# A change to a kernel

A Trainium2 kernel in Tile for eight cores. Each change is traced through the code before it is run; then its result is given, and at the end why.

## The inputs

From the reference program:

~~~python
D_MODEL = 1024
BATCH = 1
SEQ = 1024
DEPTH = 1
A_WIDTH = D_MODEL // 2
A_HEAD = 64
A_HEADS = A_WIDTH // A_HEAD
A_DECAY_RANK = 64
A_ICLR_RANK = 64
A_GATE_RANK = 128
GN_EPS = 64e-5
B_WIDTH = D_MODEL // 2
B_BLOCKS = 8
B_BLOCK = B_WIDTH // B_BLOCKS
CONV_WIDTH = 4
LRU_C = 8.0
IN_COLS = 3 * A_WIDTH + 2 * B_WIDTH + 2 * D_MODEL
N_GROUPS = 4
EXPERTS_PER_GROUP = 8
N_EXPERTS = N_GROUPS * EXPERTS_PER_GROUP
TOP_K = 2
D_EXPERT = 256
EPS = 1e-6
kernel_name = 'hybrid_rwkv7_rglru_hmoe_adaln'
~~~

The reference program's inputs, by name, type and shape, before any split over the cores:

~~~text
x: bfloat16 [1, 1024, 1024]
c: bfloat16 [1, 1024]
w_ada: bfloat16 [1, 1024, 6144]
b_ada: bfloat16 [1, 6144]
g_mix: bfloat16 [1, 1024]
w_in: bfloat16 [1, 1024, 4608]
mu_rkv: bfloat16 [1, 1536]
mu_wag: bfloat16 [1, 3, 1024]
w0: bfloat16 [1, 512]
w1: bfloat16 [1, 1024, 64]
w2: bfloat16 [1, 64, 512]
a0: bfloat16 [1, 512]
a1: bfloat16 [1, 1024, 64]
a2: bfloat16 [1, 64, 512]
g1: bfloat16 [1, 1024, 128]
g2: bfloat16 [1, 128, 512]
k_k: bfloat16 [1, 512]
k_a: bfloat16 [1, 512]
r_k: bfloat16 [1, 8, 64]
lnx_g: bfloat16 [1, 512]
lnx_b: bfloat16 [1, 512]
conv_w: bfloat16 [1, 4, 1, 512]
conv_b: bfloat16 [1, 512]
w_rgate: bfloat16 [1, 8, 64, 64]
b_rgate: bfloat16 [1, 512]
w_igate: bfloat16 [1, 8, 64, 64]
b_igate: bfloat16 [1, 512]
lam: bfloat16 [1, 512]
p_a: bfloat16 [1, 512, 1024]
p_b: bfloat16 [1, 512, 1024]
w_out: bfloat16 [1, 1024, 1024]
g_ffn: bfloat16 [1, 1024]
w_rg: bfloat16 [1, 1024, 4]
b_rg: bfloat16 [1, 4]
w_re: bfloat16 [1, 1024, 32]
b_re: bfloat16 [1, 32]
w1e: bfloat16 [1, 32, 1024, 256]
w3e: bfloat16 [1, 32, 1024, 256]
w2e: bfloat16 [1, 32, 256, 1024]
g_final: bfloat16 [1024]
w_ada_f: bfloat16 [1024, 2048]
b_ada_f: bfloat16 [2048]
~~~

## The kernel

This version passes the check below. Parts that the changes do not touch are left out, as marked.

~~~python
import math
from concourse import mybir
import concourse.bass as bass
from concourse.libnrt import PhysicalAddress
from concourse.replica_groups import get_dma_mask_from_physical, logical_to_physical_core_id
from concourse.kernels.custom_comms.mesh import tile_mesh_alltoall_device, tile_mesh_allgather_device
A = mybir.AluOpType
F = mybir.ActivationFunctionType
BF = mybir.dt.bfloat16
F32 = mybir.dt.float32
I32 = mybir.dt.int32
U32 = mybir.dt.uint32
ALLC = ("core_a", "core_b", "hbm")
G8 = [list(range(8))]
CW = 0.5 * math.exp(-0.5)
OFFS = {'Aak': 0,
 'Arb': 159776,
 'Ark': 161824,
 'Bt': 170016,
 'FT': 184352,
 'Gs': 143360,
 'H8': 88576,
 'Kt': 172064,
 'Lh': 32768,
 'M': 141312,
 'N': 141312,
 'No32': 145408,
 'No64': 147456,
 'Nt': 143360,
 'Pa': 192544,
 'Pb': 163872,
 'Pi': 63584,
 'Pm': 149504,
 'Psi': 145408,
 'Q0': 192544,
 'Q1': 196640,
 'Q2': 163872,
 'Qt0': 194592,
 'Qt1': 198688,
 'Qt2': 143360,
 'R': 28736,
 'Ro': 30816,
 'Sc': 61536,
 'St': 81920,
 'T1': 163872,
 'T1t': 165920,
 'T2': 200736,
 'T3': 165920,
 'T4': 186400,
 'T5': 194592,
 'T5t': 196640,
 'T6t': 165920,
 'Tt2': 141312,
 'Tt3': 184352,
 'Tt4': 188448,
 'Vt': 167968,
 'W': 86528,
 'X': 137216,
 'Y': 151584,
 'Y0': 157728,
 'ar': 133120,
 'av': 186400,
 'b16': 135168,
 'b1hl': 129184,
 'b2row': 36864,
 'b32': 135424,
 'bb': 18464,
 'bias': 211104,
 'blk': 207008,
 'bon': 133120,
 'bq': 188448,
 'brf': 210336,
 'brt': 18464,
 'bt0': 54112,
 'bt1': 54624,
 'bt_': 20512,
 'btmp': 28992,
 'bu0': 54368,
 'bu1': 54880,
 'c4': 44032,
 'ca': 37216,
 'cen': 208032,
 'chl': 174112,
 'csum': 38912,
 'cur': 45088,
 'cv': 210752,
 'cwa': 43008,
 'cws': 50240,
 'cwt': 44288,
 'cwv': 44160,
 'cx': 31808,
 'dg': 76896,
 'dl': 16416,
 'eg': 36864,
 'eid': 38912,
 'eidi': 50304,
 'eps': 211072,
 'ev': 16384,
 'fo0': 38912,
 'fo1': 39936,
 'fs': 102400,
 'fsq': 30720,
 'g1row': 133120,
 'g2row': 32768,
 'g2s': 135808,
 'gat': 153632,
 'gb': 151584,
 'gbn': 141312,
 'gbs': 33184,
 'gc': 36960,
 'ge': 36864,
 'gf': 33152,
 'gg': 135168,
 'gl': 155680,
 'gq': 32896,
 'h2b': 40960,
 'h2t': 32768,
 'hb': 202784,
 'heT0': 49152,
 'heT1': 49664,
 'hhl': 129024,
 'hin': 211200,
 'ho': 24608,
 'id2': 209376,
 'idb': 208864,
 'idf': 206496,
 'idx': 50176,
 'io11': 210944,
 'io128': 207520,
 'io20': 210848,
 'j128': 210496,
 'jofs': 211168,
 'k2': 155680,
 'kf': 16416,
 'kkn': 57440,
 'kt_': 16416,
 'la': 30784,
 'lane': 35968,
 'lg': 16416,
 'lm': 44032,
 'lnb': 143360,
 'lnk': 55392,
 'lp': 57440,
 'lt': 40960,
 'lv': 86016,
 'lw': 53344,
 'lwF': 53344,
 'm01': 133120,
 'm018': 210624,
 'm1g': 55136,
 'm1s': 53600,
 'm1t': 53632,
 'm2g': 210144,
 'm2s': 65536,
 'm2t': 4096,
 'm4': 44288,
 'mNb': 137984,
 'mT32': 138496,
 'mT64': 138752,
 'mTR': 137216,
 'mTb': 138240,
 'mg': 81920,
 'mhalf': 129088,
 'mhl': 90112,
 'minc': 137728,
 'mix': 122880,
 'mk': 126976,
 'mlow': 53600,
 'mod1': 129024,
 'mod2': 143872,
 'mt': 143360,
 'mup': 53856,
 'nid': 81024,
 'oh': 32768,
 'onesb': 209632,
 'onesf': 205984,
 'pab': 32768,
 'rbias': 126976,
 'rcv': 0,
 'rkk': 163872,
 'rs0': 129216,
 'rstd': 129248,
 'rt': 44416,
 'rv': 34816,
 's1': 129152,
 's2row': 38912,
 'sc_': 32768,
 'sdat': 35712,
 'sfrow': 36864,
 'sge': 32896,
 'sh01': 126976,
 'sh10': 83968,
 'shrow': 34816,
 'slot': 33024,
 'sq2': 98304,
 'sqd': 122880,
 'sqk': 53344,
 'sqs': 118784,
 'ss': 129120,
 'ssum': 35712,
 'sv': 2048,
 't8': 44480,
 'ta': 59488,
 'tg': 114688,
 'th0': 47104,
 'th1': 48128,
 'th_c': 37184,
 'thr': 211136,
 'ti': 184352,
 'tile_f': 36000,
 'tl': 31872,
 'tmq0': 61536,
 'tmq1': 16416,
 'tmq2': 2048,
 'toh': 35520,
 'tr': 0,
 'ustr': 209888,
 'v1a': 53344,
 'v1b': 209120,
 'v1t': 208544,
 'v1u': 88064,
 'v2': 81792,
 'v2d': 28736,
 'vals': 35904,
 'vc': 36896,
 'vct': 37152,
 'vid': 211008,
 'w13': 0,
 'w2a': 65536,
 'w2s': 135680,
 'wa1': 32800,
 'wa2': 32800,
 'wgc0': 81920,
 'wgc1': 90112,
 'wgc2': 98304,
 'wgc3': 106496,
 'whi': 66656,
 'win': 61536,
 'wl': 114688,
 'wlo': 71776,
 'wout': 49152,
 'wrf': 204832,
 'wrg': 81536,
 'wrs': 141312,
 'wrt': 22560,
 'x1T': 32768,
 'x1t': 94208,
 'xT': 0,
 'x_sb': 16416,
 'xc': 59488,
 'xc2': 24608,
 'xch': 26656,
 'xg0': 174112,
 'xg1': 176160,
 'xg2': 178208,
 'xg3': 180256,
 'xg4': 182304,
 'xgT0': 38912,
 'xgT1': 40960,
 'xm0': 20512,
 'xm1': 76896,
 'xm2': 114688,
 'xo': 28736,
 'xown': 190496,
 'ya': 88064,
 'yb': 159776,
 'yc': 81920,
 'yrv': 122880,
 'ysd': 137216,
 'ysq': 161824,
 'yt0': 43008,
 'yt1': 45056,
 'zer': 157728}
def input_shard_spec():
    c1 = (None, ALLC)
    return {
        "w0": c1, "a0": c1, "k_k": c1, "k_a": c1, "r_k": (None, ALLC, None), "lnx_g": c1, "lnx_b": c1,
        "conv_w": (None, None, None, ALLC), "conv_b": c1, "b_rgate": c1, "b_igate": c1, "lam": c1,
        "w2": (None, None, ALLC), "a2": (None, None, ALLC), "g2": (None, None, ALLC),
        "w_rgate": (None, ALLC, None, None), "w_igate": (None, ALLC, None, None),
    }
def kernel(tc, ins, outs):
    nc = tc.nc
    V, S, PE, PL, SY = nc.vector, nc.scalar, nc.tensor, nc.gpsimd, nc.sync
    pid = nc.partition_id()
    ins = {k: v[:] for k, v in ins.items()}
    outs = [o[:] for o in outs]
    with tc.sbuf_pool(name="sb", bufs=1) as sb, tc.psum_pool(name="ps", bufs=8) as pp:
        def T(name, shape, dt=F32):
            return sb.tile(shape, dt, name=name, tag=name, offset=OFFS[name])
        ps_n = [0]
        def PS(dt=F32):
            ps_n[0] += 1
            return pp.tile([128, 512 if dt == F32 else 1024], dt, name="ps%d" % ps_n[0], tag="ps")
        H = [slice(0, 64), slice(64, 128)]
        mm = PE.matmul
        with tc.manual_schedule():
            row = lambda ap: ap.flatten().rearrange("(r c) -> r c", c=128)
            off = {}
            def vec_tile(name, src, eng):
                o = 0
                t = T(name, [sum(k for _, k in src), 128], BF)
                for n, k in src:
                    off[n] = (name, o)
                    eng.dma_start(out=t[o:o + k, :], in_=row(ins[n]))
                    o += k
                return t
            vc = vec_tile("vc", [("c", 8)], SY)
            wa1 = T("wa1", [128, 8, 256], BF)
            wada = ins["w_ada"][0].rearrange("(k p) c -> p k c", p=128)
            S.dma_start(out=wa1[:], in_=wada[:, :, bass.ds(pid * 256, 256)])
            x_sb = T("x_sb", [128, 8, 1024], BF)
            def xload(i):
                SY.dma_start(out=x_sb[:, 2 * i:2 * i + 2, :], in_=ins["x"][0, i * 256:(i + 1) * 256, :].rearrange("(a p) d -> p a d", p=128))
            xload(0)
            v1a = vec_tile("v1a", [("g_mix", 8), ("b_ada", 48), ("mu_wag", 24)], SY)
            xload(1)
            m1s = T("m1s", [128, 2])
# ... lines 319 to 321 left out
            def late_loads():
                gate = nc.dram_tensor("gate_m1", [128, 2], F32)
                SY.dma_start(out=gate[:], in_=m1s[:])
                for q in (0, 1):
                    SY.dma_start(out=win[:, :, q, :], in_=wv[:, :, bass.ds(pid * 64 + 512 * q, 64)])
                xload(2)
                xload(3)
                for n, lo, hi in (("w1", 0, 64), ("a1", 64, 128), ("g1", 128, 256)):
                    SY.dma_start(out=wl[:, :, lo:hi], in_=ins[n][0].rearrange("(k p) c -> p k c", p=128))
                for q in (3, 2, 4):
                    SY.dma_start(out=win[:, :, q, :], in_=wv[:, :, bass.ds(pid * 64 + 512 * q, 64)])
            onesf = T("onesf", [128, 128])
            PL.memset(onesf[:], 1.0)
            idf = T("idf", [128, 128])
            PL.affine_select(idf[:], onesf[:], [[-1, 128]], A.is_equal, 0.0, base=0, channel_multiplier=1)
            mhalf = T("mhalf", [128, 8])
            V.memset(mhalf[:], -0.5)
            eps = T("eps", [128, 4])
            V.memset(eps[:, 0:1], 1e-12)
# ... lines 341 to 350 left out
            V.tensor_copy(idb[:], idf[:])
            mk = T("mk", [128, 1024], BF)
            PL.memset(mk[:], 1.0)
            PL.memset(mk[:, 0:1], 0.0)
            pv = PS(BF)
            PE.transpose(pv[:, 0:8], vc[:], idb[0:8, 0:8])
            vct = T("vct", [128, 8])
            V.tensor_copy(vct[:], pv[:, 0:8])
            VCA = lambda n, lo, hi: (v1t if off[n][0] == "v1a" else v1u)[:, off[n][1] + lo:off[n][1] + hi]
            VC = lambda n, j=0: VCA(n, 8 * j, 8 * j + 8)
            th_c = T("th_c", [128, 8])
            S.activation(th_c[:], vct[:], F.Tanh, scale=0.5)
            ca = T("ca", [128, 8])
            V.scalar_tensor_tensor(ca[:], th_c[:], 1.0, vct[:], A.add, A.mult)
            V.tensor_scalar(ca[:], ca[:], 0.5, None, A.mult)
            chl = T("chl", [128, 8, 2], BF)
            V.tensor_copy(chl[:, :, 0], ca[:])
            V.tensor_tensor(chl[:, :, 1], ca[:], chl[:, :, 0], A.subtract)
            def xtrans(i):
                pt = PS(BF)
                for k in range(8):
                    PE.transpose(pt[:, k * 128:(k + 1) * 128], x_sb[:, i, k * 128:(k + 1) * 128], idb[:])
                V.tensor_copy(xT[:, :, 1 + i * 128:1 + (i + 1) * 128], pt[:].rearrange("p (k c) -> p k c", k=8))
            ss = T("ss", [128, 8])
            sqs = T("sqs", [128, 1024])
            sqd = T("sqd", [128, 1024])
            def xsq(i, eng):
                if eng is S:
                    S.activation(sqs[:], x_sb[:, i, :], F.Square, accum_out=ss[:, i:i + 1])
                else:
                    V.scalar_tensor_tensor(sqd[:], x_sb[:, i, :], 1.0, x_sb[:, i, :], A.mult, A.mult, accum_out=ss[:, i:i + 1])
            xsq(0, S)
            xsq(1, S)
# ... lines 384 to 393 left out
            m1g = T("m1g", [128, 8, 2])
            tile_mesh_allgather_device(tc, m1g[:], m1s[:], "R P F -> S P R F", replica_groups=G8)
            late_loads()
            v2 = T("v2", [18, 64], BF)
# ... lines 398 to 410 left out
            for h in H:
                SY.dma_start(out=wrg[h, 0, :], in_=ins["w_rgate"][0, 0])
                SY.dma_start(out=wrg[h, 1, :], in_=ins["w_igate"][0, 0])
            w2s = T("w2s", [128, 64], BF)
            SY.dma_start(out=w2s[0:64, :], in_=ins["w2"][0])
            SY.dma_start(out=w2s[64:128, :], in_=ins["a2"][0])
            g2s = T("g2s", [128, 64], BF)
            SY.dma_start(out=g2s[:], in_=ins["g2"][0])
            v1b = vec_tile("v1b", [("g_ffn", 8), ("g_final", 8), ("b_ada_f", 16)], SY)
            wgc = [T("wgc%d" % b, [128, 8, 512], BF) for b in range(4)]
# ... lines 421 to 429 left out
            mup = T("mup", [128, 64])
            minc = T("minc", [128, 64])
            for h in range(2):
                PL.affine_select(mlow[H[h], :], onesf[H[h], 0:64], [[-1, 64]], A.is_gt, 0.0, base=0, channel_multiplier=1)
                PL.affine_select(mup[H[h], :], onesf[H[h], 0:64], [[1, 64]], A.is_gt, 0.0, base=0, channel_multiplier=-1)
                PL.affine_select(minc[H[h], :], onesf[H[h], 0:64], [[1, 64]], A.is_ge, 0.0, base=0, channel_multiplier=-1)
            b16 = T("b16", [128, 4, 16])
            b32 = T("b32", [128, 2, 32])
            for h in range(2):
                t1 = T("bt%d" % h, [128, 4, 16])
                PL.affine_select(t1[H[h], :, :], onesf[H[h], 0:64].rearrange("p (a b) -> p a b", a=4), [[-16, 4], [0, 16]], A.is_ge, 0.0, base=0, channel_multiplier=1)
                PL.affine_select(b16[H[h], :, :], t1[H[h], :, :], [[16, 4], [0, 16]], A.is_ge, 0.0, base=15, channel_multiplier=-1)
                t2 = T("bu%d" % h, [128, 2, 32])
                PL.affine_select(t2[H[h], :, :], onesf[H[h], 0:64].rearrange("p (a b) -> p a b", a=2), [[-32, 2], [0, 32]], A.is_ge, 0.0, base=0, channel_multiplier=1)
                PL.affine_select(b32[H[h], :, :], t2[H[h], :, :], [[32, 2], [0, 32]], A.is_ge, 0.0, base=31, channel_multiplier=-1)
            b16f = b16[:].rearrange("p a b -> p (a b)")
            b32f = b32[:].rearrange("p a b -> p (a b)")
            mNb = T("mNb", [128, 64])
            mTb = T("mTb", [128, 64])
            mT32 = T("mT32", [128, 64])
            mT64 = T("mT64", [128, 64])
            mTR = T("mTR", [128, 2, 64])
            m01 = T("m01", [128, 8, 64])
            PL.memset(m01[:], 1.0)
            PL.memset(m01[:, :, 0:1], 0.0)
            pv1 = PS(BF)
            PE.transpose(pv1[:, 0:80], v1a[:], idb[0:80, 0:80])
# ... lines 457 to 462 left out
            V.tensor_copy(id2[64:128, :], idf[64:128, 64:128])
            V.scalar_tensor_tensor(mNb[:], mlow[:], -1.0, b16f, A.mult, A.mult)
            V.scalar_tensor_tensor(mTb[:], mup[:], -1.0, b16f, A.mult, A.mult)
            V.scalar_tensor_tensor(mT32[:], mup[:], -1.0, b32f, A.mult, A.mult)
            V.scalar_tensor_tensor(mT64[:], mup[:], -1.0, mT32[:], A.mult, A.subtract)
            V.tensor_tensor(mT32[:], mT32[:], mTb[:], A.subtract)
            V.tensor_scalar(mTR[:, 0, :], mup[:], -1.0, None, A.mult)
            V.tensor_copy(mTR[:, 1, :], minc[:])
            mod1 = T("mod1", [128, 16])
            V.tensor_tensor(mod1[:], m1g[:].rearrange("p r f -> p (r f)"), VCA("b_ada", 0, 16), A.add)
            b1 = mod1[:, 0:8]
            s1 = T("s1", [128, 8])
            V.scalar_tensor_tensor(s1[:], mod1[:, 8:16], 1.0, VC("g_mix"), A.add, A.mult)
            b1hl = T("b1hl", [128, 8, 2], BF)
            V.tensor_copy(b1hl[:, :, 0], b1)
            V.tensor_tensor(b1hl[:, :, 1], b1, b1hl[:, :, 0], A.subtract)
            whi = T("whi", [128, 8, 320], BF)
            wlo = T("wlo", [128, 8, 320], BF)
            def wscale(k, lo, hi):
                wk = win[:, k, lo:hi, :].rearrange("p q c -> p (q c)")
                S.activation(whi[:, k, lo * 64:hi * 64], wk, F.Copy, scale=s1[:, k:k + 1])
                V.scalar_tensor_tensor(wlo[:, k, lo * 64:hi * 64], wk, s1[:, k:k + 1], whi[:, k, lo * 64:hi * 64], A.mult, A.subtract)
            for k in range(4):
                wscale(k, 0, 2)
# ... lines 487 to 490 left out
            def project(q):
                pq = PS()
                n = 0
                for k in range(8):
                    for w in (whi, wlo):
                        for h in range(2):
                            mm(pq[H[h], :], w[:, k, q * 64:(q + 1) * 64], xT[:, k, 1 + h * 512:1 + (h + 1) * 512], start=n == 0, stop=n == 15)
                        n += 1
                return pq
            def evict(q, pq):
                V.tensor_tensor(cur[:, q, 4:516], pq[:], R[:], A.mult)
                S.activation(cur[:, q, 4:516], cur[:, q, 4:516], F.Identity, bias=bias[:, q:q + 1])
                V.tensor_copy(cur[64:128, q, 0:4], cur[0:64, q, 512:516])
# ... lines 504 to 507 left out
            xsq(7, V)
            lwF = T("lwF", [128, 8, 256])
            PL.tensor_copy(lwF[:, :, 0:128], wl[:, :, 0:128])
            PL.tensor_copy(lwF[:, :, 128:256], wl[:, :, 128:256])
            rs0 = T("rs0", [128, 8])
            V.tensor_scalar(rs0[:], ss[:], 1.0 / 1024, 1e-6, A.mult, A.add)
            rstd = T("rstd", [128, 8])
            PL.tensor_tensor(rstd[:], rs0[:], mhalf[:], A.pow)
            for k in range(8):
                wscale(k, 2, 5)
            for i in range(8):
                if i % 2:
                    S.activation(dg[:, 1 + i * 128:1 + (i + 1) * 128], idf[:], F.Copy, scale=rstd[:, i:i + 1])
                else:
                    V.tensor_scalar(dg[:, 1 + i * 128:1 + (i + 1) * 128], idf[:], rstd[:, i:i + 1], None, A.mult)
            pR = PS()
            for i in range(8):
                mm(pR[H[i // 4], (i % 4) * 128:(i % 4 + 1) * 128], onesf[:, 0:64], dg[:, 1 + i * 128:1 + (i + 1) * 128], start=True, stop=True)
            pRo = PS()
            mm(pRo[:, 0:129], onesf[:], dg[:, bass.ds(pid * 128, 129)], start=True, stop=True)
            pq0 = project(0)
            xo = T("xo", [128, 8, 129], BF)
            V.tensor_copy(xo[:], xT[:, :, bass.ds(pid * 128, 129)])
            Ro = T("Ro", [128, 129])
            V.tensor_copy(Ro[:], pRo[:, 0:129])
            ho = T("ho", [128, 8, 129])
            V.tensor_tensor(ho[:], xo[:], Ro[:].unsqueeze(1).to_broadcast([128, 8, 129]), A.mult)
            for k in range(8):
                if k % 2:
                    S.activation(ho[:, k, :], ho[:, k, :], F.Identity, scale=s1[:, k:k + 1], bias=mod1[:, k:k + 1])
                else:
                    V.tensor_scalar(ho[:, k, :], ho[:, k, :], s1[:, k:k + 1], mod1[:, k:k + 1], A.mult, A.add)
            V.tensor_tensor(ho[:, :, 0], ho[:, :, 0], mk[:, bass.ds(pid * 128, 1)].to_broadcast([128, 8]), A.mult)
            dl = T("dl", [128, 8, 128])
            V.tensor_tensor(dl[:], ho[:, :, 0:128], ho[:, :, 1:129], A.subtract)
            xm = [T("xm%d" % j, [128, 8, 128]) for j in range(3)]
            for k in range(8):
                for j in range(2):
                    V.scalar_tensor_tensor(xm[j][:, k, :], dl[:, k, :], VC("mu_wag", j)[:, k:k + 1], ho[:, k, 1:129], A.mult, A.add)
            PL.tensor_tensor(xm[2][:], dl[:], VC("mu_wag", 2).unsqueeze(2).to_broadcast([128, 8, 128]), A.mult)
            PL.tensor_tensor(xm[2][:], xm[2][:], ho[:, :, 1:129], A.add)
            pb = PS()
            for q in range(5):
                for h in range(2):
                    for k in range(8):
                        mm(pb[H[h], 2 * q:2 * q + 2], win[:, k, q, :], b1hl[:, k, :], start=k == 0, stop=k == 7)
            bt = T("btmp", [128, 10])
            V.tensor_copy(bt[:], pb[:, 0:10])
            bias = T("bias", [128, 5])
            bv = bt[:].rearrange("p (a b) -> p a b", b=2)
            V.tensor_tensor(bias[:], bv[:, :, 0], bv[:, :, 1], A.add)
            v2d = T("v2d", [18, 128], BF)
            V.tensor_copy(v2d[:, 0:64], v2[:])
            V.tensor_copy(v2d[:, 64:128], v2[:])
            pv2 = PS(BF)
            PE.transpose(pv2[:, 0:18], v2d[:], idb[0:18, 0:18])
            cv = T("cv", [128, 18])
            V.tensor_copy(cv[:], pv2[:, 0:18])
            CV = lambda n, j=0: cv[:, c2[n] + j:c2[n] + j + 1]
            cx = T("cx", [128, 16])
            V.tensor_scalar(cx[:, 0:3], cv[:, c2["mu"]:c2["mu"] + 3], -1.0, 1.0, A.mult, A.add)
            V.tensor_scalar(cx[:, 3:5], cv[:, c2["w0"]:c2["w0"] + 2], 0.5, None, A.mult)
            V.tensor_scalar(cx[:, 5:6], CV("k_a"), 0.5, None, A.mult)
            V.tensor_scalar(cx[:, 6:7], CV("k_a"), -0.5, 1.0, A.mult, A.add)
            V.tensor_scalar(cx[:, 7:9], cv[:, c2["b_rgate"]:c2["b_rgate"] + 2], 0.5, None, A.mult)
            tl = T("tl", [128, 4])
            V.tensor_scalar(tl[:, 3:4], CV("lam"), -1.0, 0.0, A.mult, A.max)
            R = T("R", [128, 512])
            V.tensor_copy(R[:], pR[:])
            pL = PS()
            for k in range(8):
                for j in range(2):
                    mm(pL[H[j], 0:128], lwF[:, k, H[j]], xm[j][:, k, :], start=k == 0, stop=k == 7)
            for k in range(8):
                mm(pL[:, 128:256], lwF[:, k, 128:256], xm[2][:, k, :], start=k == 0, stop=k == 7)
            pq3 = project(3)
            mix = T("mix", [128, 3, 512])
            rr_, kk_, vv_ = mix[:, 0, :], mix[:, 1, :], mix[:, 2, :]
            def mixq(q):
                tmq = T("tmq%d" % q, [128, 512])
                S.activation(tmq[:], cur[:, q, 4:516], F.Copy, scale=cx[:, q:q + 1])
                V.scalar_tensor_tensor(mix[:, q, :], cur[:, q, 3:515], CV("mu", q), tmq[:], A.mult, A.add)
            evict(1, pq1)
            evict(0, pq0)
            mixq(1)
            mixq(0)
            la = T("la", [128, 2, 128])
            S.activation(la[0:64, 0, :], pL[0:64, 0:128], F.Tanh)
            V.tensor_copy(la[64:128, 0, :], pL[64:128, 0:128])
            S.activation(la[:, 1, :], pL[:, 128:256], F.Tanh, scale=0.5)
            V.tensor_scalar(la[:, 1, :], la[:, 1, :], 0.5, 0.5, A.mult, A.add)
            lp = T("lp", [128, 2, 2, 128], BF)
            V.tensor_copy(lp[:, 0], la[:])
            V.tensor_tensor(lp[:, 1], la[:], lp[:, 0], A.subtract)
            lg = T("lg", [128, 8, 512], BF)
            tile_mesh_allgather_device(tc, lg[:], lp[:].rearrange("p a b c -> p (a b c)"), "R P F -> S P R F", replica_groups=G8)
            lgv = lg[:].rearrange("p r (a b c) -> p r a b c", a=2, b=2)
            sqk = T("sqk", [128, 512])
            S.activation(sqk[:], kk_, F.Square, scale=CV("k_k"))
            S.activation(tl[:, 0:1], CV("lam"), F.Abs)
            S.preload_act_table_set("natural_log_exp_and_others")
            S.activation(tl[:, 1:2], tl[:, 0:1], F.Exp, scale=-1.0)
            S.activation(tl[:, 2:3], tl[:, 1:2], F.Ln, bias=1.0)
            V.tensor_tensor(cx[:, 9:10], tl[:, 2:3], tl[:, 3:4], A.add)
            V.tensor_scalar(cx[:, 9:10], cx[:, 9:10], 4.0, None, A.mult)
            hhl = T("hhl", [128, 2, 8, 128], BF)
            V.tensor_copy(hhl[:, 0], ho[:, :, 1:129])
            V.tensor_tensor(hhl[:, 1], ho[:, :, 1:129], hhl[:, 0], A.subtract)
            pkk = PS()
            mm(pkk[:], blk[:], sqk[:], start=True, stop=True)
            lnk = T("lnk", [128, 512])
            S.activation(lnk[:], pkk[:], F.Ln, bias=eps[:, 0:1])
            S.activation(lnk[:], lnk[:], F.Exp, scale=-0.5)
            S.preload_act_table_set("exp_and_others")
            kkn = T("kkn", [128, 512])
            V.scalar_tensor_tensor(kkn[:], kk_, CV("k_k"), lnk[:], A.mult, A.mult)
            pq2 = project(2)
            evict(3, pq3)
            xc = T("xc", [128, 512])
            xc2 = T("xc2", [128, 512])
            V.tensor_scalar(xc[:], cur[:, 3, 4:516], CV("conv", 3), CV("conv_b"), A.mult, A.add)
            V.scalar_tensor_tensor(xc2[:], cur[:, 3, 3:515], CV("conv", 2), xc[:], A.mult, A.add)
            V.scalar_tensor_tensor(xc[:], cur[:, 3, 2:514], CV("conv", 1), xc2[:], A.mult, A.add)
            V.scalar_tensor_tensor(xc2[:], cur[:, 3, 1:513], CV("conv", 0), xc[:], A.mult, A.add)
            xch = T("xch", [128, 2, 512], BF)
            S.copy(xch[:, 0, :], xc2[:])
            V.tensor_tensor(xch[:, 1, :], xc2[:], xch[:, 0, :], A.subtract)
            tg = T("tg", [128, 16, 128])
            def gate_units():
                for b in range(4):
                    pgt = PS()
                    for j in range(4):
                        n = 0
                        for k in range(8):
                            for l in range(2):
                                mm(pgt[:, j * 128:(j + 1) * 128], wgc[b][:, k, j * 128:(j + 1) * 128], hhl[:, l, k, :], start=n == 0, stop=n == 15)
                                n += 1
                                if n % 4 == 0:
                                    gdone[b] = (pgt, b * 16 + j * 4 + n // 4)
                                    yield
            gdone = {}
            gu = gate_units()
            def fill(n):
                for _ in range(n):
                    next(gu, None)
            def gate_tanh(b):
                S.activation(tg[:, b * 4:b * 4 + 4, :].rearrange("p a t -> p (a t)"), gdone[b][0][:], F.Tanh, scale=0.5)
            pz, pa, pgg = PS(), PS(), PS()
            for h in range(2):
                for l in range(2):
                    rr = slice(h * 4, h * 4 + 4)
                    mm(pz[H[h], :], w2s[0:64, :], lgv[0:64, rr, l, 0, :], start=l == 0, stop=l == 1)
            for h in range(2):
                for l in range(2):
                    rr = slice(h * 4, h * 4 + 4)
                    mm(pa[H[h], :], w2s[64:128, :], lgv[64:128, rr, l, 0, :], start=l == 0, stop=l == 1)
                    mm(pgg[H[h], :], g2s[:], lgv[:, rr, l, 1, :], start=l == 0, stop=l == 1)
            pq4 = project(4)
            lw = T("lw", [128, 8, 64])
            fl = lambda t: t[:].rearrange("p c t -> p (c t)")
            S.activation(fl(lw), pz[:], F.Tanh, scale=0.5, bias=cx[:, 3:4])
            ta = T("ta", [128, 512])
            S.activation(ta[:], pa[:], F.Tanh, scale=0.5, bias=cx[:, 4:5])
            V.tensor_scalar(lw[:], lw[:], 1.0, None, A.add)
            Sc = T("Sc", [128, 8, 64])
            V.tensor_tensor_scan(fl(Sc), m01[:].rearrange("p c t -> p (c t)"), fl(lw), 0.0, A.mult, A.add)
            Pm = T("Pm", [128, 8, 65])
            V.memset(Pm[:, :, 0:1], 1.0)
            Pi = T("Pi", [128, 8, 64])
            S.activation(Pi[:], Sc[:], F.Exp, scale=CW)
            S.activation(Pm[:, :, 1:65], Sc[:], F.Exp, scale=-CW)
            gat = T("gat", [128, 512])
            S.copy(gat[:], pgg[:])
            c8 = lambda ap: ap.rearrange("p (c t) -> p c t", c=8)
            kf = T("kf", [128, 512])
            PL.tensor_scalar(kf[:], ta[:], cx[:, 5:6], cx[:, 6:7], A.mult, A.add)
            k2 = T("k2", [128, 512])
            PL.tensor_tensor(k2[:], kk_, kf[:], A.mult)
            bb = T("bb", [128, 512])
            V.scalar_tensor_tensor(bb[:], ta[:], 1.0, kkn[:], A.add, A.mult)
            bt_ = T("bt_", [128, 8, 64])
            V.scalar_tensor_tensor(bt_[:], c8(bb[:]), 0.5, Pi[:], A.mult, A.mult)
            ar = T("ar", [128, 8, 2, 64])
            V.tensor_tensor(ar[:, :, 0, :], c8(kkn[:]), Pm[:, :, 0:64], A.mult)
            V.tensor_tensor(ar[:, :, 1, :], c8(rr_), Pm[:, :, 1:65], A.mult)
            kt_ = T("kt_", [128, 8, 64])
            V.tensor_tensor(kt_[:], c8(k2[:]), Pi[:], A.mult)
            wrt = T("wrt", [128, 8, 36], BF)
            SY.dma_start(out=wrt[:, :, 0:4], in_=ins["w_rg"][0].rearrange("(k p) c -> p k c", p=128))
            SY.dma_start(out=wrt[:, :, 4:36], in_=ins["w_re"][0].rearrange("(k p) c -> p k c", p=128))
            brt = T("brt", [1, 36], BF)
            SY.dma_start(out=brt[:, 0:4], in_=ins["b_rg"])
            SY.dma_start(out=brt[:, 4:36], in_=ins["b_re"])
            hall = nc.dram_tensor("hall", [1024, 1024], BF)
            ybuf = nc.dram_tensor("ybuf", [1024, 1024], BF)
            zer = T("zer", [128, 1024], BF)
            def prod(width, lhs, rhs):
                nb = (8 * width) // 512
                ts = [PS() for _ in range(nb)]
                per = 512 // width
                for c in range(8):
                    for h in range(2):
                        mm(ts[c // per][H[h], (c % per) * width:(c % per + 1) * width], lhs(c, h), rhs(c, h), start=True, stop=True)
                return ts
            bt_l = lambda c, h: bt_[H[h], c, :]
            kt_l = lambda c, h: kt_[H[h], c, :]
            ar_l = lambda c, h: ar[H[h], c, :, :].rearrange("p a t -> p (a t)")
            a_l = lambda c, h: ar[H[h], c, 0, :]
            idh = lambda c, h: idf[H[h], H[h]]
            nidh = lambda c, h: nid[H[h], H[h]]
            m8 = lambda m: m[:].unsqueeze(1).to_broadcast([128, 8, 64])
            p8 = lambda p: p[:].rearrange("p (c t) -> p c t", c=8)
            sq = lambda t: (lambda c, h: t[H[h], c, :])
            pN = prod(64, a_l, bt_l)[0]
            N = T("N", [128, 8, 64])
            V.tensor_tensor(N[:], p8(pN), m8(mNb), A.mult)
            pTR = prod(128, bt_l, ar_l)
            Nt = T("Nt", [128, 8, 64])
# ... lines 726 to 729 left out
            Ark = T("Ark", [128, 8, 64])
            m4 = lambda m: m[:].unsqueeze(1).to_broadcast([128, 4, 64])
            for b in range(2):
                p4 = pTR[b][:].rearrange("p (c a t) -> p c a t", c=4, a=2)
                V.tensor_tensor(Nt[:, b * 4:b * 4 + 4, :], p4[:, :, 0, :], m4(mTb), A.mult)
                V.tensor_tensor(No32[:, b * 4:b * 4 + 4, :], p4[:, :, 0, :], m4(mT32), A.mult)
                V.tensor_tensor(No64[:, b * 4:b * 4 + 4, :], p4[:, :, 0, :], m4(mT64), A.mult)
                V.tensor_tensor(Arb[:, b * 4:b * 4 + 4, :], p4[:, :, 1, :], m4(minc), A.mult)
            T1 = T("T1", [128, 8, 64])
            T1t = T("T1t", [128, 8, 64])
            V.tensor_tensor(T1[:], N[:], m8(id2), A.add)
            V.tensor_tensor(T1t[:], Nt[:], m8(id2), A.add)
            pKR = prod(128, kt_l, ar_l)
            mneg = mTR[:, 0, :]
            for b in range(2):
                p4 = pKR[b][:].rearrange("p (c a t) -> p c a t", c=4, a=2)
                V.tensor_tensor(Aak[:, b * 4:b * 4 + 4, :], p4[:, :, 0, :], mneg.unsqueeze(1).to_broadcast([128, 4, 64]), A.mult)
                V.tensor_tensor(Ark[:, b * 4:b * 4 + 4, :], p4[:, :, 1, :], m4(minc), A.mult)
            Vt = T("Vt", [128, 8, 64])
            Bt = T("Bt", [128, 8, 64])
            Kt = T("Kt", [128, 8, 64])
            X = T("X", [128, 8, 128])
            v8 = vv_.rearrange("p (c t) -> p c t", c=8)
            S.copy(Bt[:], p8(prod(64, bt_l, idh)[0]))
            S.copy(Kt[:], p8(prod(64, kt_l, idh)[0]))
            S.copy(X[:, :, 0:64], p8(prod(64, a_l, nidh)[0]))
            evict(2, pq2)
            mixq(2)
            V.tensor_tensor(gb[:], pq4[:], R[:], A.mult)
            fill(4)
            S.copy(Vt[:], p8(prod(64, lambda c, h: v8[H[h], c, :], idh)[0]))
            pg = [PS(), PS()]
            for j in range(2):
                for h in range(2):
                    for l in range(2):
                        mm(pg[j][H[h], :], wrg[H[h], j, :], xch[H[h], l, :], start=l == 0, stop=l == 1)
            pm2 = PS()
            for i in range(6):
# ... lines 768 to 774 left out
            PL.memset(zer[:], 0.0)
            SY.dma_start(out=ybuf[:].rearrange("(r p) d -> p r d", p=128), in_=zer[:].unsqueeze(1).to_broadcast([128, 8, 1024]))
            onesb = T("onesb", [128, 128], BF)
            PL.memset(onesb[:], 1.0)
            ustr = T("ustr", [128, 128], BF)
            PL.affine_select(ustr[:], onesb[:], [[1, 128]], A.is_gt, 0.0, base=0, channel_multiplier=-1)
            PL.tensor_tensor(ustr[:], ustr[:], onesb[:], A.subtract)
            thr = T("thr", [128, 7])
            PL.iota(thr[:], [[128, 7]], base=128, channel_multiplier=0, allow_small_or_imprecise_dtypes=True)
# ... lines 784 to 799 left out
            NX = 5
# ... lines 801 to 806 left out
            ti = T("ti", [128, 512])
            S.activation(tr[:], pg[0][:], F.Tanh, scale=0.5, bias=cx[:, 7:8])
            S.activation(ti[:], pg[1][:], F.Tanh, scale=0.5, bias=cx[:, 8:9])
            sv = T("sv", [128, 512])
            V.tensor_scalar(sv[:], tr[:], cx[:, 9:10], cx[:, 9:10], A.mult, A.add)
            V.scalar_tensor_tensor(ti[:], ti[:], 1.0, xc2[:], A.add, A.mult)
            tsv = tr
            S.activation(tsv[:], sv[:], F.Tanh)
            av = T("av", [128, 512])
            S.activation(av[:], sv[:], F.Exp, scale=-1.0)
            bq = T("bq", [128, 512])
            V.tensor_tensor(bq[:], av[:], av[:], A.mult)
# ... lines 819 to 824 left out
            m2g = T("m2g", [128, 8, 6])
            tile_mesh_allgather_device(tc, m2g[:], m2s[:], "R P F -> S P R F", replica_groups=G8)
            fill(4)
            pab = T("pab", [128, 8, 1024], BF)
# ... lines 829 to 834 left out
            for j in range(4):
                SY.dma_start(out=w13[:, j, :, 0:256], in_=ins["w1e"][0][bass.ds(pid + 8 * j, 1)].rearrange("o (k p) f -> p (o k) f", p=128))
                SY.dma_start(out=w13[:, j, :, 256:512], in_=ins["w3e"][0][bass.ds(pid + 8 * j, 1)].rearrange("o (k p) f -> p (o k) f", p=128))
                SY.dma_start(out=w2a[:, j], in_=ins["w2e"][0][bass.ds(pid + 8 * j, 1)].rearrange("o (k p) f -> p (o k) f", p=128))
            xown = T("xown", [128, 1024], BF)
            SY.dma_start(out=xown[:], in_=ins["x"][0, bass.ds(pid * 128, 128), :])
            def tt(name):
                return T(name, [128, 8, 64])
            Q, Qt, Tc, Tt = N, Nt, T1, T1t
            for j in range(4):
# ... lines 845 to 853 left out
                if j == 1:
                    lnb = T("lnb", [128, 512])
                    S.preload_act_table_set("natural_log_exp_and_others")
                    S.activation(lnb[:], bq[:], F.Ln, bias=eps[:, 1:2])
                    S.activation(lnb[:], lnb[:], F.Exp, scale=0.5)
                    V.scalar_tensor_tensor(ti[:], ti[:], 0.5, lnb[:], A.mult, A.mult)
                    hb = T("hb", [128, 512])
# ... lines 861 to 876 left out
            def bcast(name, j0, dt):
                t = T(name, [128, 1024], dt)
                for b in range(2):
                    px = PS()
                    for j in range(4):
                        sel = idb[0:48, j0 + b * 4 + j:j0 + b * 4 + j + 1].to_broadcast([48, 128])
                        mm(px[:, j * 128:(j + 1) * 128], sel, mt[:, 0, :], start=True, stop=dt == BF)
                        if dt == F32:
                            mm(px[:, j * 128:(j + 1) * 128], sel, mt[:, 1, :], start=False, stop=True)
                    S.copy(t[:, b * 512:(b + 1) * 512], px[:])
                return t
            M = T("M", [128, 8, 128])
# ... lines 889 to 895 left out
            FT = tt("FT")
            V.tensor_tensor(FT[:], p8(prod(64, m1_l, sq(Bt))[0]), m8(id2), A.add)
            def prod2(l1, r1, l2, r2):
                p = PS()
                for c in range(8):
                    for h in range(2):
                        o = p[H[h], c * 64:(c + 1) * 64]
                        mm(o, l1(c, h), r1(c, h), start=True, stop=False)
                        mm(o, l2(c, h), r2(c, h), start=False, stop=True)
                return p
# ... lines 906 to 910 left out
            W = tt("W")
# ... lines 912 to 915 left out
            def ysplit(src, dp, h, lo_eng):
                d = ysd[H[dp], h * 4:h * 4 + 4, :, :]
                s4 = src[H[h], :].rearrange("p (r t) -> p r t", r=4)
                S.copy(d[:, :, 0, :], s4)
                if h == dp:
                    V.tensor_tensor(d[:, :, 1, :], s4, d[:, :, 0, :], A.subtract)
                else:
                    f = T("sh%d%d" % (dp, h), [128, 512])
                    S.copy(f[H[dp], :], src[H[h], :])
                    V.tensor_tensor(d[:, :, 1, :], f[H[dp], :].rearrange("p (r t) -> p r t", r=4), d[:, :, 0, :], A.subtract)
# ... lines 926 to 965 left out
            Y = T("Y", [128, 512])
# ... lines 967 to 1164 left out
            def egather(i):
                PL.indirect_dma_start(xgs[i % NX][:], None, hall[:], bass.IndirectOffsetOnAxis(ap=idx[:, i:i + 1], axis=0), bounds_check=1023, oob_is_err=False)
            ew = {}
            scat = []
            def estage_t(i):
                sfx = "%d" % (i % 2)
                xg = xgs[i % NX]
                pt = PS(BF)
                for k in range(8):
                    PE.transpose(pt[:, k * 128:(k + 1) * 128], xg[:, k * 128:(k + 1) * 128], idb[:])
                xgT = T("xgT" + sfx, [128, 1024], BF)
                V.tensor_copy(xgT[:, 0:512], pt[:, 0:512])
                S.copy(xgT[:, 512:1024], pt[:, 512:1024])
                e = slice(i, i + 1) if i < 4 else bass.ds(PE.value_load(eidi[0:1, i - 4:i - 3], min_val=0, max_val=3), 1)
                ew[i] = (xgT, e)
# ... lines 1180 to 1218 left out
            def overflow(lo, hi):
                for i in range(lo, hi):
                    egather(i)
                estage_t(lo)
                for i in range(lo, hi):
                    if i + 1 < hi:
                        estage_t(i + 1)
                    estage_h(i)
                    estage_y(i)
# ... lines 1228 to 1254 left out
            def route(arm):
                r = arm.logical % 8
                ph = lambda q: logical_to_physical_core_id(arm.logical - r + q, arm.node_id_4)
                return r, ph
# ... lines 1259 to 1276 left out
~~~

## The check

Each version is built for the chip and then run in the instruction-level simulator with its race detector on. The run must end, and the outputs must be finite and agree with the reference within bounds. A version can fail by a data race, a semaphore race, a deadlock, NaN or inf, wrong values, a read of memory that it has not written, or a refusal by the build. The simulator fills memory that was never written with NaN and refuses most reads of bytes that still belong to an earlier tile. Tile gives a tile its slot at its first write; tiles of one tag take their slots in the order in which the code first writes them, while other ready work may be reordered; a deadlock over slots is found when the kernel is built.

## Change 1, to the kernel above

~~~diff
--- before.py
+++ after.py
@@ -29,7 +29,7 @@
  'Nt': 143360,
  'Pa': 192544,
  'Pb': 163872,
- 'Pi': 63584,
+ 'Pi': 78944,
  'Pm': 149504,
  'Psi': 145408,
  'Q0': 192544,
@@ -40,7 +40,7 @@
  'Qt2': 143360,
  'R': 28736,
  'Ro': 30816,
- 'Sc': 61536,
+ 'Sc': 76896,
  'St': 81920,
  'T1': 163872,
  'T1t': 165920,
@@ -55,26 +55,26 @@
  'Tt4': 188448,
  'Vt': 167968,
  'W': 86528,
- 'X': 137216,
+ 'X': 133120,
  'Y': 151584,
  'Y0': 157728,
- 'ar': 133120,
+ 'ar': 129024,
  'av': 186400,
- 'b16': 135168,
- 'b1hl': 129184,
+ 'b16': 131072,
+ 'b1hl': 132000,
  'b2row': 36864,
- 'b32': 135424,
+ 'b32': 131328,
  'bb': 18464,
  'bias': 211104,
  'blk': 207008,
- 'bon': 133120,
+ 'bon': 129024,
  'bq': 188448,
  'brf': 210336,
  'brt': 18464,
  'bt0': 54112,
  'bt1': 54624,
  'bt_': 20512,
- 'btmp': 28992,
+ 'btmp': 32064,
  'bu0': 54368,
  'bu1': 54880,
  'c4': 44032,
@@ -100,9 +100,9 @@
  'fo1': 39936,
  'fs': 102400,
  'fsq': 30720,
- 'g1row': 133120,
+ 'g1row': 126976,
  'g2row': 32768,
- 'g2s': 135808,
+ 'g2s': 131712,
  'gat': 153632,
  'gb': 151584,
  'gbn': 141312,
@@ -110,7 +110,7 @@
  'gc': 36960,
  'ge': 36864,
  'gf': 33152,
- 'gg': 135168,
+ 'gg': 131072,
  'gl': 155680,
  'gq': 32896,
  'h2b': 40960,
@@ -118,7 +118,7 @@
  'hb': 202784,
  'heT0': 49152,
  'heT1': 49664,
- 'hhl': 129024,
+ 'hhl': 137216,
  'hin': 211200,
  'ho': 24608,
  'id2': 209376,
@@ -132,20 +132,20 @@
  'jofs': 211168,
  'k2': 155680,
  'kf': 16416,
- 'kkn': 57440,
+ 'kkn': 53344,
  'kt_': 16416,
  'la': 30784,
  'lane': 35968,
  'lg': 16416,
  'lm': 44032,
  'lnb': 143360,
- 'lnk': 55392,
- 'lp': 57440,
+ 'lnk': 59488,
+ 'lp': 65632,
  'lt': 40960,
  'lv': 86016,
- 'lw': 53344,
+ 'lw': 63584,
  'lwF': 53344,
- 'm01': 133120,
+ 'm01': 129024,
  'm018': 210624,
  'm1g': 55136,
  'm1s': 53600,
@@ -154,19 +154,19 @@
  'm2s': 65536,
  'm2t': 4096,
  'm4': 44288,
- 'mNb': 137984,
- 'mT32': 138496,
- 'mT64': 138752,
- 'mTR': 137216,
- 'mTb': 138240,
+ 'mNb': 133888,
+ 'mT32': 134400,
+ 'mT64': 134656,
+ 'mTR': 133120,
+ 'mTb': 134144,
  'mg': 81920,
- 'mhalf': 129088,
+ 'mhalf': 131904,
  'mhl': 90112,
- 'minc': 137728,
+ 'minc': 133632,
  'mix': 122880,
  'mk': 126976,
  'mlow': 53600,
- 'mod1': 129024,
+ 'mod1': 131840,
  'mod2': 143872,
  'mt': 143360,
  'mup': 53856,
@@ -175,32 +175,32 @@
  'onesb': 209632,
  'onesf': 205984,
  'pab': 32768,
- 'rbias': 126976,
+ 'rbias': 131072,
  'rcv': 0,
  'rkk': 163872,
- 'rs0': 129216,
- 'rstd': 129248,
+ 'rs0': 132032,
+ 'rstd': 132064,
  'rt': 44416,
  'rv': 34816,
- 's1': 129152,
+ 's1': 131968,
  's2row': 38912,
  'sc_': 32768,
  'sdat': 35712,
  'sfrow': 36864,
  'sge': 32896,
- 'sh01': 126976,
+ 'sh01': 131072,
  'sh10': 83968,
  'shrow': 34816,
  'slot': 33024,
  'sq2': 98304,
  'sqd': 122880,
- 'sqk': 53344,
+ 'sqk': 57440,
  'sqs': 118784,
- 'ss': 129120,
+ 'ss': 131936,
  'ssum': 35712,
  'sv': 2048,
  't8': 44480,
- 'ta': 59488,
+ 'ta': 55392,
  'tg': 114688,
  'th0': 47104,
  'th1': 48128,
@@ -208,9 +208,9 @@
  'thr': 211136,
  'ti': 184352,
  'tile_f': 36000,
- 'tl': 31872,
- 'tmq0': 61536,
- 'tmq1': 16416,
+ 'tl': 30784,
+ 'tmq0': 55392,
+ 'tmq1': 53344,
  'tmq2': 2048,
  'toh': 35520,
  'tr': 0,
@@ -220,14 +220,14 @@
  'v1t': 208544,
  'v1u': 88064,
  'v2': 81792,
- 'v2d': 28736,
+ 'v2d': 31808,
  'vals': 35904,
  'vc': 36896,
  'vct': 37152,
  'vid': 211008,
  'w13': 0,
  'w2a': 65536,
- 'w2s': 135680,
+ 'w2s': 131584,
  'wa1': 32800,
  'wa2': 32800,
  'wgc0': 81920,
@@ -247,9 +247,9 @@
  'x1t': 94208,
  'xT': 0,
  'x_sb': 16416,
- 'xc': 59488,
- 'xc2': 24608,
- 'xch': 26656,
+ 'xc': 55392,
+ 'xc2': 57440,
+ 'xch': 61536,
  'xg0': 174112,
  'xg1': 176160,
  'xg2': 178208,
@@ -266,7 +266,7 @@
  'yb': 159776,
  'yc': 81920,
  'yrv': 122880,
- 'ysd': 137216,
+ 'ysd': 133120,
  'ysq': 161824,
  'yt0': 43008,
  'yt1': 45056,
@@ -532,25 +532,38 @@
             V.tensor_copy(Ro[:], pRo[:, 0:129])
             ho = T("ho", [128, 8, 129])
             V.tensor_tensor(ho[:], xo[:], Ro[:].unsqueeze(1).to_broadcast([128, 8, 129]), A.mult)
-            for k in range(8):
-                if k % 2:
+            for k in (0, 1, 2, 3, 4, 5, 6, 7):
+                if k in (1, 3, 5):
                     S.activation(ho[:, k, :], ho[:, k, :], F.Identity, scale=s1[:, k:k + 1], bias=mod1[:, k:k + 1])
                 else:
                     V.tensor_scalar(ho[:, k, :], ho[:, k, :], s1[:, k:k + 1], mod1[:, k:k + 1], A.mult, A.add)
-            V.tensor_tensor(ho[:, :, 0], ho[:, :, 0], mk[:, bass.ds(pid * 128, 1)].to_broadcast([128, 8]), A.mult)
             dl = T("dl", [128, 8, 128])
-            V.tensor_tensor(dl[:], ho[:, :, 0:128], ho[:, :, 1:129], A.subtract)
             xm = [T("xm%d" % j, [128, 8, 128]) for j in range(3)]
-            for k in range(8):
-                for j in range(2):
-                    V.scalar_tensor_tensor(xm[j][:, k, :], dl[:, k, :], VC("mu_wag", j)[:, k:k + 1], ho[:, k, 1:129], A.mult, A.add)
-            PL.tensor_tensor(xm[2][:], dl[:], VC("mu_wag", 2).unsqueeze(2).to_broadcast([128, 8, 128]), A.mult)
-            PL.tensor_tensor(xm[2][:], xm[2][:], ho[:, :, 1:129], A.add)
+            K2 = [slice(0, 4), slice(4, 8)]
+            for kk in K2:
+                V.tensor_tensor(ho[:, kk, 0], ho[:, kk, 0], mk[:, bass.ds(pid * 128, 1)].to_broadcast([128, 4]), A.mult)
+                V.tensor_tensor(dl[:, kk, :], ho[:, kk, 0:128], ho[:, kk, 1:129], A.subtract)
+            for j, kr in ((0, range(0, 4)), (0, range(4, 8)), (2, range(4, 8))):
+                for k in kr:
+                    S.activation(xm[j][:, k, :], dl[:, k, :], F.Copy, scale=VC("mu_wag", j)[:, k:k + 1])
+            PL.tensor_tensor(xm[2][:, 0:4, :], dl[:, 0:4, :], VCA("mu_wag", 16, 20).unsqueeze(2).to_broadcast([128, 4, 128]), A.mult)
+            for kk in K2:
+                for k in range(kk.start, kk.stop):
+                    V.scalar_tensor_tensor(xm[1][:, k, :], dl[:, k, :], VC("mu_wag", 1)[:, k:k + 1], ho[:, k, 1:129], A.mult, A.add)
+                V.tensor_tensor(xm[0][:, kk, :], xm[0][:, kk, :], ho[:, kk, 1:129], A.add)
+                PL.tensor_tensor(xm[2][:, kk, :], xm[2][:, kk, :], ho[:, kk, 1:129], A.add)
             pb = PS()
             for q in range(5):
                 for h in range(2):
                     for k in range(8):
                         mm(pb[H[h], 2 * q:2 * q + 2], win[:, k, q, :], b1hl[:, k, :], start=k == 0, stop=k == 7)
+            pL, pG_ = PS(), PS()
+            for kk in K2:
+                for j in (1, 0):
+                    for k in range(kk.start, kk.stop):
+                        mm(pL[H[j], 0:128], lwF[:, k, H[j]], xm[j][:, k, :], start=k == 0, stop=k == 7)
+                for k in range(kk.start, kk.stop):
+                    mm(pG_[:, 0:128], lwF[:, k, 128:256], xm[2][:, k, :], start=k == 0, stop=k == 7)
             bt = T("btmp", [128, 10])
             V.tensor_copy(bt[:], pb[:, 0:10])
             bias = T("bias", [128, 5])
@@ -561,6 +574,21 @@
             V.tensor_copy(v2d[:, 64:128], v2[:])
             pv2 = PS(BF)
             PE.transpose(pv2[:, 0:18], v2d[:], idb[0:18, 0:18])
+            R = T("R", [128, 512])
+            V.tensor_copy(R[:], pR[:])
+            la = T("la", [128, 2, 128])
+            lp = T("lp", [128, 2, 2, 128], BF)
+            S.activation(la[0:64, 0, :], pL[0:64, 0:128], F.Tanh)
+            V.tensor_copy(la[64:128, 0, :], pL[64:128, 0:128])
+            V.tensor_copy(lp[:, 0, 0], la[:, 0])
+            V.tensor_tensor(lp[:, 1, 0], la[:, 0], lp[:, 0, 0], A.subtract)
+            S.activation(la[:, 1, :], pG_[:, 0:128], F.Tanh, scale=0.5)
+            V.tensor_scalar(la[:, 1, :], la[:, 1, :], 0.5, 0.5, A.mult, A.add)
+            V.tensor_copy(lp[:, 0, 1], la[:, 1])
+            V.tensor_tensor(lp[:, 1, 1], la[:, 1], lp[:, 0, 1], A.subtract)
+            lg = T("lg", [128, 8, 512], BF)
+            tile_mesh_allgather_device(tc, lg[:], lp[:].rearrange("p a b c -> p (a b c)"), "R P F -> S P R F", replica_groups=G8)
+            lgv = lg[:].rearrange("p r (a b c) -> p r a b c", a=2, b=2)
             cv = T("cv", [128, 18])
             V.tensor_copy(cv[:], pv2[:, 0:18])
             CV = lambda n, j=0: cv[:, c2[n] + j:c2[n] + j + 1]
@@ -572,14 +600,6 @@
             V.tensor_scalar(cx[:, 7:9], cv[:, c2["b_rgate"]:c2["b_rgate"] + 2], 0.5, None, A.mult)
             tl = T("tl", [128, 4])
             V.tensor_scalar(tl[:, 3:4], CV("lam"), -1.0, 0.0, A.mult, A.max)
-            R = T("R", [128, 512])
-            V.tensor_copy(R[:], pR[:])
-            pL = PS()
-            for k in range(8):
-                for j in range(2):
-                    mm(pL[H[j], 0:128], lwF[:, k, H[j]], xm[j][:, k, :], start=k == 0, stop=k == 7)
-            for k in range(8):
-                mm(pL[:, 128:256], lwF[:, k, 128:256], xm[2][:, k, :], start=k == 0, stop=k == 7)
             pq3 = project(3)
             mix = T("mix", [128, 3, 512])
             rr_, kk_, vv_ = mix[:, 0, :], mix[:, 1, :], mix[:, 2, :]
@@ -591,17 +611,6 @@
             evict(0, pq0)
             mixq(1)
             mixq(0)
-            la = T("la", [128, 2, 128])
-            S.activation(la[0:64, 0, :], pL[0:64, 0:128], F.Tanh)
-            V.tensor_copy(la[64:128, 0, :], pL[64:128, 0:128])
-            S.activation(la[:, 1, :], pL[:, 128:256], F.Tanh, scale=0.5)
-            V.tensor_scalar(la[:, 1, :], la[:, 1, :], 0.5, 0.5, A.mult, A.add)
-            lp = T("lp", [128, 2, 2, 128], BF)
-            V.tensor_copy(lp[:, 0], la[:])
-            V.tensor_tensor(lp[:, 1], la[:], lp[:, 0], A.subtract)
-            lg = T("lg", [128, 8, 512], BF)
-            tile_mesh_allgather_device(tc, lg[:], lp[:].rearrange("p a b c -> p (a b c)"), "R P F -> S P R F", replica_groups=G8)
-            lgv = lg[:].rearrange("p r (a b c) -> p r a b c", a=2, b=2)
             sqk = T("sqk", [128, 512])
             S.activation(sqk[:], kk_, F.Square, scale=CV("k_k"))
             S.activation(tl[:, 0:1], CV("lam"), F.Abs)
@@ -610,9 +619,6 @@
             S.activation(tl[:, 2:3], tl[:, 1:2], F.Ln, bias=1.0)
             V.tensor_tensor(cx[:, 9:10], tl[:, 2:3], tl[:, 3:4], A.add)
             V.tensor_scalar(cx[:, 9:10], cx[:, 9:10], 4.0, None, A.mult)
-            hhl = T("hhl", [128, 2, 8, 128], BF)
-            V.tensor_copy(hhl[:, 0], ho[:, :, 1:129])
-            V.tensor_tensor(hhl[:, 1], ho[:, :, 1:129], hhl[:, 0], A.subtract)
             pkk = PS()
             mm(pkk[:], blk[:], sqk[:], start=True, stop=True)
             lnk = T("lnk", [128, 512])
@@ -631,7 +637,6 @@
             V.scalar_tensor_tensor(xc2[:], cur[:, 3, 1:513], CV("conv", 0), xc[:], A.mult, A.add)
             xch = T("xch", [128, 2, 512], BF)
             S.copy(xch[:, 0, :], xc2[:])
-            V.tensor_tensor(xch[:, 1, :], xc2[:], xch[:, 0, :], A.subtract)
             tg = T("tg", [128, 16, 128])
             def gate_units():
                 for b in range(4):
@@ -692,6 +697,7 @@
             V.tensor_tensor(ar[:, :, 1, :], c8(rr_), Pm[:, :, 1:65], A.mult)
             kt_ = T("kt_", [128, 8, 64])
             V.tensor_tensor(kt_[:], c8(k2[:]), Pi[:], A.mult)
+            V.tensor_tensor(xch[:, 1, :], xc2[:], xch[:, 0, :], A.subtract)
             wrt = T("wrt", [128, 8, 36], BF)
             SY.dma_start(out=wrt[:, :, 0:4], in_=ins["w_rg"][0].rearrange("(k p) c -> p k c", p=128))
             SY.dma_start(out=wrt[:, :, 4:36], in_=ins["w_re"][0].rearrange("(k p) c -> p k c", p=128))
@@ -749,6 +755,9 @@
             Bt = T("Bt", [128, 8, 64])
             Kt = T("Kt", [128, 8, 64])
             X = T("X", [128, 8, 128])
+            hhl = T("hhl", [128, 2, 8, 128], BF)
+            V.tensor_copy(hhl[:, 0], ho[:, :, 1:129])
+            V.tensor_tensor(hhl[:, 1], ho[:, :, 1:129], hhl[:, 0], A.subtract)
             v8 = vv_.rearrange("p (c t) -> p c t", c=8)
             S.copy(Bt[:], p8(prod(64, bt_l, idh)[0]))
             S.copy(Kt[:], p8(prod(64, kt_l, idh)[0]))
~~~

### Trace

1. The hunks in order.
 - OFFS: the old 133120–141312 block (ar, X, masks, ysd, bon, gg and others) goes down by 4096. `hhl` goes up to 137216, and the small tiles (mod1, s1, ss, rstd and others) go to 131840–132096.
 - OFFS: `lp`, `lw`, `xch`, `xc`, `xc2`, `kkn`, `lnk`, `sqk`, `ta`, `tmq0`, `tmq1`, `Sc`, `Pi`, `tl`, `btmp`, `v2d`, `g1row`, `rbias` and `sh01` move.
 - The `ho`/`dl`/`xm` work is split into K halves and redistributed over S, V and PL.
 - The `pL` matmuls move up, and the third product gets its own bank, `pG_`.
 - `R`, `la`, `lp`, `lg` and the allgather move above `cv`.
 - `xch[:, 1, :]` moves below `kt_`, and `hhl` moves below `X`.

2. Values of the split `xm`. `VCA("mu_wag", 16, 20)` is columns 0..3 of j=2, since VC(n, 2) spans 16..24. S multiplies xm[2] for k=4..7 and PL for k=0..3; PL then adds `ho` to both halves. xm[0] is multiplied by S for k=0..7 and `ho` is added by V. xm[1] is fused over k=0..7. Each k of each j is written before its add. `mk[...]` broadcasts to [128, 4], matching `ho[:, kk, 0]`. In each half the masking precedes the `dl` subtraction. All operands are in SBUF, so PL touches no PSUM, and F.Copy with a [128,1] scale is an ACTIVATE scale pointer.

3. Accumulation groups. Does the interleave break a `first_mm`? In `pL`, the j=1 group (partitions 64–127) opens at k=0, then j=0 (partitions 0–63) opens, and both resume at k=4. The Trainium skill's PSUM page says that `first_mm` clears a bank only in the quadrants written, so neither group clears the other. The third product covers all quadrants; it now has `pG_`, a separate live tile and so a separate bank. Each group has start at k=0 and stop at k=7.

4. PSUM slots. In printed order: pR, pRo, pq0, pb, pL, pG_, pv2, pq3, with pq1 already held. Would pq3 have to take pq1's slot, while `evict(1, pq1)` comes later? By pq3's first write, pRo, pb, pL, pG_, pR and pv2 have had their last read in code order. Only pq1 and pq0 remain, so free slots exist. Strict rotation is excluded by the unchanged part: pq2, pz, pa, pgg, pq4, pN, pTR×2 fill eight slots, and pKR[0] is the ninth while pq2 is read only at `evict(2, pq2)`. Freed slots suffice.

5. Bytes 16416–32800.
 - `lg` is 16416–24608, over `dl` (to 20512) and `xm0` (to 24608). Their last readers, the `xm` instructions and the `pL` matmuls, now precede it. `tmq1` would have hit it and is moved.
 - `R` is 28736–30784 over `xo`, which the `ho` product read last.
 - `la` is 30784–31808 over the tail of `xo` and over `Ro` (30816–31332), both dead.
 - `v2d` is 31808–32064 and `btmp` 32064–32104, both clear of `R` and `la`.
 - `cx` (31808–31872) overlies `v2d`, last read by the pv2 transpose, which comes before `cv` and `cx`.
 - `tl` (30784–30800) overlies `la`, whose last read is the `lp[:, 1, 1]` subtraction, above it.

6. `ho` (24608–28736) must now live until `hhl`. Does anything overwrite it between? `xc2` and `xch` formerly sat there and are now at 57440 and 61536. `kt_` ends at 18464, `bb` at 20512, `bt_` at 22560 and `wrt` at 23136. `R` starts at 28736. `w13` is loaded far below `hhl`. Nothing printed in between enters the range.

7. Bytes 53344–66656. `lwF` is 53344–61536, last read by `pL`/`pG_`. After that:
 - `tmq1` 53344–55392, then `kkn`.
 - `tmq0` 55392–57440, then `xc`, then `ta`. `xc` is last read by the final `xc2` write, before `ta`.
 - `sqk` 57440–59488, read by `pkk`, then `xc2`.
 - `lnk` 59488–61536.
 `win` is 61536–66656, last read by the `pb` matmuls. `xch` takes 61536–63584, `lw` 63584–65632 and `lp` 65632–66656, so they abut and do not overlap. `whi` starts at 66656, so project(3), (2) and (4) still read intact weights.

8. `Sc` 76896–78944 and `Pi` 78944–80992 lie over `dg` and `xm1`, whose last matmuls precede them. `wlo` ends at 76896 and `nid` starts at 81024. `w2a` (65536–81920) now also covers `Sc` and `Pi`; their last printed reads are the `Pm` Exp and the `kt_` product, above the `w2a` loads.

9. `wout` at 49152 would, at 16384 bytes, reach 65536, over `xc2` and `xch`. Its load is not printed. The last printed `xc2` read is the `ti` product and the last `xch` read is the `pg` matmuls, both ahead of `pab`. The unseen line carries no finding.

10. The shifted block. `m01` 129024–131072, `b16` to 131328, `b32` to 131584, `w2s` to 131712, `g2s` to 131840, `mod1` to 131904, `mhalf` to 131936, `ss` to 131968, `s1` to 132000, `b1hl` to 132032, `rs0` to 132064, `rstd` to 132096: disjoint. `mk` ends at 129024. `ar` (129024–133120) overwrites all of them. Last reads: the scan for `m01`, pz/pa/pgg for `w2s` and `g2s`, and the `ho`, `wscale` and `dg` work for the rest, all before `ar`. `X` (133120–137216) overlies the masks; `minc` and `mneg` are last read for `Ark` and `Aak`, before X's copy.

11. `hhl` is 137216–141312: 2·8·128·2 = 4096 bytes, up to `N`. No other printed offset falls inside after the shift; `X` and `ysd` end at 137216 if `ysd` keeps 4096 bytes. The generator `gate_units` names `hhl` before its assignment, but its body runs only at `next`. The first printed `fill(4)` follows both `hhl` writes, so the closure is bound and the bytes are written.

12. `xch[:, 1, :]` reads `xc2` and `xch[:, 0, :]`, both written earlier and unmoved by later tiles. Its readers, the `pg` matmuls, come after it. Closed by the `pg` loop's position.

13. `lp` layout. `lp[:, 0, b]` is the rounded `la[:, b]` and `lp[:, 1, b]` the remainder, for b=0 and 1. That is the former content, and `lgv` is read with (l, 0) and (l, 1) as before. All four quarters are written before the allgather.

14. `g1row`, `rbias` and `sh01`. If `g1row` is a float32 row it spans 126976–131072, over the last third of `mix` and over `bon`. `sh01` is 131072–133120, over `gg`. Their order against the last reads of `gg`, `bon` and `vv_` is in left-out lines. The sizes fit up to `ysd` at 133120 where `rbias` is at most 2048 bytes.

15. No printed line gives a conflict. The riskiest access is the late `hhl` read of `ho`; it closes because `xc2` and `xch` left 24608–28736 and the first `fill(4)` follows. What remains open is the late reuse around 126976–133120 in unseen lines. The forecast is that the version passes.

Verdict before the run: it passes the check (chance of passing: 85 in 100).

### Result

The version passed the check.

## Why change 1 passed

A near version deadlocked:

~~~text
concourse.bass_interp.DeadlockException: Deadlock detected!
Tile tmq1_743 (needed by I-744, InstActivation from kernel.py::608) is waiting for a slot of tag 'tmq1' (without tag= or offset=, a tile's tag is its name) of pool 'sb' (bufs=1); live tiles on the bytes of that tag's free slots: lg_686.
Tile wrt_886 (needed by I-887, InstDMACopy from kernel.py::702) is waiting for a slot of tag 'wrt' (without tag= or offset=, a tile's tag is its name) of pool 'sb' (bufs=1); live tiles on the bytes of that tag's free slots: lg_686.
If tiles on the same bytes must be live at the same time, give one of them other bytes, for example with offset= or a larger ring window.
[cut]
~~~

From that version to this one (the hunks that bear on the fault; 16 others are left out):

~~~diff
--- before.py
+++ after.py
@@ -209,7 +209,7 @@
  'ti': 184352,
  'tile_f': 36000,
- 'tl': 31872,
- 'tmq0': 61536,
- 'tmq1': 16416,
+ 'tl': 30784,
+ 'tmq0': 55392,
+ 'tmq1': 53344,
  'tmq2': 2048,
  'toh': 35520,
@@ -248,7 +248,7 @@
  'xT': 0,
  'x_sb': 16416,
- 'xc': 59488,
- 'xc2': 24608,
- 'xch': 26656,
+ 'xc': 55392,
+ 'xc2': 57440,
+ 'xch': 61536,
  'xg0': 174112,
  'xg1': 176160,
~~~

The tightest place is `lg`. Change 1 raises its allgather above `mixq(1)`, so `lg` (8192 bytes, 16416–24608) is live from there until the `pz`, `pa` and `pgg` matmuls read `lgv`. Any tile first written in between on these bytes waits for those matmuls, and it deadlocks if they in turn wait for it, directly or through an engine's queue.

The hunks printed from the near version differ only in offsets. There `'tmq1': 16416` put 2048 bytes on the live `lg`, and the message says so: tmq1_743 waits for its slot while lg_686 holds the bytes. The wait likely closes into a cycle: `mixq(1)` feeds `kk_`, then `sqk`, then the `pkk` matmul, which precedes the `lgv` matmuls in the TensorE code order under `tc.manual_schedule()`. So `lg` is never released. The `wrt` line is likely a consequence, since `wrt` (22560–23136) comes after those matmuls; it keeps its offset here and passes.

`'tmq1': 53344` breaks this. It lies on `lwF`, whose last readers, the `pL` and `pG_` matmuls, come before `mixq(1)`. The rule, from the message, is that tiles on the same bytes cannot be live together. The kernel before the change was protected by order: `mixq(1)` stood above the allgather.

The message is cut. `xc2` at 24608, on `ho` still awaited by the late `hhl`, likely blocked that version too (not run alone).

On a chip. No chip run of this version is shown, and a pass in the simulator leaves that open.

The trace in hindsight. The forecast was right. Step 5 decided it with "`tmq1` would have hit it and is moved", and step 7 gave the new home, 53344–55392 on dead `lwF`. One detail of step 10 is false, without harm: not all "the rest" was last read by the `ho`, `wscale` and `dg` work. In the printed code `b1hl` is last read by the `pb` matmuls, `b16` and `b32` by the mask products, and `mhalf` by the `rstd` power, all still before `ar`. The recounted ends agree: `lg` 24608, `ho` 28736, `lwF` 61536, `win` 66656, `ar` 133120, `hhl` 141312.

Step 15 named the late `hhl` read of `ho` as riskiest; the printed message names `lg` and `tmq1`, though the `ho` concern is likely real as well.

Step 4's held `pq1`, step 9's `wout` size and step 14's `g1row`, `rbias` and `sh01` rested on left-out lines. The pass settles these doubts for the check.

To carry over. When a change moves a tile's first write earlier, or its last read later, in a kernel with fixed offsets, list every tile first written inside the longer lifetime and check that none that shares its bytes is one whose first write the releasing read must wait for, directly or through an engine's queue.
